# A change to a kernel

A Trainium2 kernel in raw Bass. Each change is traced through the code before it is run; then its result is given, and at the end why.

## The inputs

From the reference program:

~~~python
D_MODEL = 1024
BATCH = 1
SEQ = 1024
DEPTH = 2
N_EVEN = (DEPTH + 1) // 2
N_ODD = DEPTH // 2
MLA_HEADS = 8
MLA_NOPE = 64
MLA_ROPE = 32
MLA_V = 64
MLA_Q_RANK = 256
MLA_KV_RANK = 128
MLA_COLS = MLA_Q_RANK + MLA_KV_RANK + MLA_ROPE
MLA_SCALE = (MLA_NOPE + MLA_ROPE) ** -0.5
Q_BLOCK = 128
GDN_HEADS = 8
GDN_DK = 64
GDN_DV = 64
GDN_CONV = 4
GDN_CHUNK = 64
GDN_QKV = GDN_HEADS * (2 * GDN_DK + GDN_DV)
GDN_COLS = GDN_QKV + 2 * GDN_HEADS + GDN_HEADS * GDN_DV
HY_IN = MLA_COLS + GDN_COLS
HY_MIX = MLA_HEADS * MLA_V + GDN_HEADS * GDN_DV
RET_HEADS = 8
RET_DK = D_MODEL // RET_HEADS
RET_DV = 2 * D_MODEL // RET_HEADS
RET_CHUNK = 128
RET_IN = RET_HEADS * (2 * RET_DK + 2 * RET_DV)
RET_MIX = RET_HEADS * RET_DV
N_GROUPS = 4
EXPERTS_PER_GROUP = 8
N_EXPERTS = N_GROUPS * EXPERTS_PER_GROUP
TOP_K_IN_GROUP = 2
EXPERT_FF = 512
MOE_BLOCK = 128
ROPE_BASE = 10000.0
LN_EPS = 1e-5
RMS_EPS = 1e-6
DEEPNORM_ALPHA = (2.0 * DEPTH) ** 0.25
N_MOD = 6
~~~

The reference program's inputs, by name, type and shape:

~~~text
x: float32 [1, 1024, 1024]
c: float32 [1, 1024]
positions: int32 [1, 1024]
ada_w: float32 [2, 1024, 6144]
ada_b: float32 [2, 6144]
ln_mix_g: float32 [2, 1024]
ln_mix_b: float32 [2, 1024]
ln_ffn_g: float32 [2, 1024]
ln_ffn_b: float32 [2, 1024]
hy_w_in: float32 [1, 1024, 2480]
mla_q_norm: float32 [1, 256]
mla_w_uq: float32 [1, 256, 768]
mla_kv_norm: float32 [1, 128]
mla_w_ukv: float32 [1, 128, 1024]
gdn_conv_w: float32 [1, 4, 1536]
gdn_a_log: float32 [1, 8]
gdn_dt_bias: float32 [1, 8]
gdn_norm: float32 [1, 64]
hy_w_out: float32 [1, 1024, 1024]
ret_w_in: float32 [1, 1024, 6144]
ret_gn_g: float32 [1, 2048]
ret_gn_b: float32 [1, 2048]
ret_w_out: float32 [1, 2048, 1024]
moe_w_group: float32 [2, 1024, 4]
moe_b_group: float32 [2, 4]
moe_w_expert: float32 [2, 1024, 32]
moe_b_expert: float32 [2, 32]
moe_w_gate: float32 [2, 32, 1024, 512]
moe_w_up: float32 [2, 32, 1024, 512]
moe_w_down: float32 [2, 32, 512, 1024]
~~~

## The kernel

This version passes the check below. Parts that the changes do not touch are left out, as marked.

~~~python
import math
from contextlib import ExitStack
import numpy as np
import concourse.bass as bass
from concourse import mybir
from concourse.alu_op_type import AluOpType as ALU
P = 128
D = 1024
T = 1024
NT = T // P
KD = D // P
DEPTH = 2
NMOD = 6
# ... lines 14 to 17 left out
HEADS = 8
# ... lines 19 to 22 left out
GD = 64
# ... lines 24 to 27 left out
RDK, RDV = 128, 256
RET_MIX = HEADS * RDV
NG, EPG = 4, 8
NE = NG * EPG
FF = 512
# ... lines 33 to 36 left out
UNIT = 3
SPARE = 2
# ... lines 39 to 50 left out
class Chain:
    def __init__(self, eng, sem, base=0):
        self.eng, self.sem, self.base, self.n = eng, sem, base, 0
# ... lines 54 to 59 left out
class Program:
    def __init__(self, nc, io):
        self.nc, self.io = nc, io
        self.keep = ExitStack()
        self.stages, self.left, self.cleared = 0, [], []
    def sb(self, ctx, name, shape, dt=F32):
        return ctx.enter_context(self.nc.sbuf_tensor(name, shape, dt))
    def ps(self, ctx, name, shape, dt=F32):
        return ctx.enter_context(self.nc.psum_tensor(name, shape, dt))
    def sems(self, ctx, tag, *names):
        while self.cleared and self.cleared[0][0] < self.stages:
            for h in self.cleared.pop(0)[1]:
                self.nc.release_semaphore(h)
        got = [self.nc.alloc_semaphore(f"{tag}_{n}") for n in names]
        ctx.callback(self.left.extend, got)
        return got
# ... lines 76 to 78 left out
        for _ in range(n):
# ... lines 80 to 87 left out
    def stage(self, ctx):
# ... lines 89 to 92 left out
        return ctx.enter_context(self.nc.Block(no_gpsimd_drain=True))
def ada_panel(io, v, kk):
    layer, m = v // NMOD, v % NMOD
    return io["ada_w"][layer, kk * P:(kk + 1) * P, m * D:(m + 1) * D]
def constants(g, x, hw):
    nc, io = g.nc, g.io
# ... lines 99 to 102 left out
    g.before = g.sb(k, "before", [P, P])
# ... lines 104 to 268 left out
class Turn:
    def __init__(self, g, ctx, tag, layer, which, norm=None):
        self.g, self.norm = g, norm
        self.pt = [g.ps(ctx, f"{tag}_pt{i}", [P, 512]) for i in range(2)]
        self.turned, self.act_out, self.dve_out = g.sems(ctx, tag, "turned", "act_out", "dve_out")
        self.shift, self.scale = g.mod[:, layer, 3 * which, :], g.mod[:, layer, 3 * which + 1, :]
        if norm:
            self.plain = self.shift, self.scale
            self.folded, = g.sems(ctx, tag, "folded")
            self.scale = g.sb(ctx, f"{tag}_scale", [P, KD])[:, :]
            self.shift = g.sb(ctx, f"{tag}_shift", [P, KD])[:, :]
# ... lines 280 to 328 left out
class GatedDelta:
    def __init__(self, g, ctx):
        sb = lambda name, shape: g.sb(ctx, "gd_" + name, shape)
        self.qkvT = sb("qkvT", [P, CT, T])
        self.beta = sb("beta", [P, NT, HEADS])
        self.gcol = sb("gcol", [P, NT, HEADS])
        self.ek = sb("ek", [P, NT, HEADS])
        self.egs = sb("egs", [P, NT, HEADS // 2])
        self.rows_dram = g.nc.dram_tensor("gd_rows", [NT * HEADS, P], F32).ap()
        self.inv_dram = [[g.nc.dram_tensor(f"gd_inv{k}{u}", [P, HEADS * 64], F32).ap() for u in range(2)] for k in range(2)]
        self.low_dram = [g.nc.dram_tensor(f"gd_low{u}", [64, 256], F32).ap() for u in range(2)]
class ConvolveWeights:
    def __init__(self, g, ctx):
        self.w = [ctx.enter_context(g.nc.sbuf_tensor(f"gc_w{u}", [P, KD, P], F32, side="right")) for u in range(2)]
        self.w_in = g.sems(ctx, "gc", "w_in0", "w_in1")
        self.cols = g.io["hy_w_in"][0].rearrange("(k p) n -> p k n", p=P)[:, :, MLA_COLS:MLA_COLS + QKV]
    def load(self, sp, m):
        sp.dma_start(self.w[m % 2][:, :, :], self.cols[:, :, m * P:(m + 1) * P]).then_inc(self.w_in[m % 2], 16)
def gdn_convolve(g, o, d, cw):
    nc, io = g.nc, g.io
    H = HEADS
    NQK = 2 * H * GD // P
    with ExitStack() as ctx:
# ... lines 352 to 354 left out
        rn = [g.sb(ctx, f"gc_rn{u}", [P, T]) for u in range(2)]
# ... lines 356 to 385 left out
        def _(sp):
# ... lines 387 to 409 left out
            sp.dma_start(o.ffn_dram.rearrange("m (n c) -> (m n) c", c=P), o.ffn_rows[:, :]).then_inc(o.ffn_out, 16)
        @block.gpsimd
        def _(pool):
# ... lines 413 to 421 left out
            for t in range(NT):
                gt = o.gate[:, t, :].rearrange("p (h d) -> p h d", d=GD)
                pool.tensor_tensor(gt, gt, bc(onorm[:, :].unsqueeze(1), [P, H, GD]), ALU.mult).then_inc(gained, 1)
# ... lines 425 to 466 left out
        def _(dve):
# ... lines 468 to 508 left out
            def normal(m):
                dve.wait_ge(rnd, m + 1)
                dve.scalar_tensor_tensor(out=d.qkvT[:, m, :], in0=d.qkvT[:, m, :], scalar=GD ** -0.5 if m < NQK // 2 else 1.0,
                                         in1=rn[m % 2][:, :], op0=ALU.mult, op1=ALU.mult).then_inc(normed, 1)
# ... lines 513 to 548 left out
            dve.tensor_copy(o.ffn_rows[:, :], pm[0:2 * KD, 128:256]).then_inc(ffn_kept, 1)
        @block.scalar
        def _(act):
# ... lines 552 to 558 left out
            def roots(m):
                act.wait_ge(ssd, m + 1)
                if m >= 2:
                    act.wait_ge(normed, m - 1)
                act.activation(rn[m % 2][:, :], pn[:, :], ACT.Ln, bias=eps[:, 0:1]).then_inc(lnd, 1)
                act.wait_ge(lnd, m + 1)
                act.activation(rn[m % 2][:, :], rn[m % 2][:, :], ACT.Exp, scale=-0.5).then_inc(rnd, 1)
# ... lines 566 to 580 left out
class HybridWeights:
    def __init__(self, g, ctx):
        self.NA = MLA_COLS + 2 * HEADS
        right = lambda name, n: ctx.enter_context(g.nc.sbuf_tensor("hi_" + name, [P, KD, n], F32, side="right"))
        self.wa, self.wg = right("wa", self.NA), right("wg", HEADS * GD)
        self.w_in, self.gate_w_in = g.sems(ctx, "hi", "w_in", "gate_w_in")
# ... lines 587 to 593 left out
def hybrid_inputs(g, o, hw):
    nc, io = g.nc, g.io
# ... lines 596 to 598 left out
    with ExitStack() as ctx:
# ... lines 600 to 606 left out
        ffn_rows = g.sb(ctx, "hi_ffn_rows", [2 * KD, P])
# ... lines 608 to 628 left out
        def _(sp):
            sp.dma_start(wq[:, :, :], io["mla_w_uq"][0].rearrange("(k p) n -> p k n", p=P)).then_inc(w2_in, 16)
            sp.dma_start(wv[:, :, :], io["mla_w_ukv"][0].rearrange("p (h n) -> p h n", h=HEADS)).then_inc(w2_in, 16)
            for v in range(FIRST, NMOD):
                for kk in range(KD):
                    if v > FIRST:
                        sp.wait_ge(added, (v - FIRST - 1) * KD + kk + 1)
                    sp.dma_start(o.mixT[:, kk, :], ada_panel(io, v, kk)).then_inc(ada_in[kk], 16)
            o.load_keys(sp, io)
            sp.wait_ge(ffn_kept, 1)
            sp.dma_start(ffn_dram.rearrange("m (n c) -> (m n) c", c=P), ffn_rows[:, :]).then_inc(ffn_out, 16)
# ... lines 640 to 712 left out
        def _(act):
            for t in range(NT):
                act.wait_ge(proj, t + 1)
                act.activation(o.gate[:, t, :], pg[t % 2][:, :], ACT.Silu).then_inc(gated, 1)
# ... lines 717 to 738 left out
        def _(dve):
# ... lines 740 to 783 left out
            dve.tensor_copy(ffn_rows[:, :], pq[1][0:2 * KD, 512:512 + P]).then_inc(ffn_kept, 1)
# ... lines 785 to 798 left out
def attention(g, o, cw):
    nc, io = g.nc, g.io
# ... lines 801 to 809 left out
    with ExitStack() as ctx:
# ... lines 811 to 824 left out
        (krok, prepd, kept, qfirst, scored, maxed, probs, turned, pTok, pv, invd, normed, mixd) = g.sems(
            ctx, "at", "krok", "prepd", "kept", "qfirst", "scored", "maxed", "probs", "turned", "pTok",
            "pv", "invd", "normed", "mixd")
# ... lines 828 to 841 left out
        def _(pe):
# ... lines 843 to 869 left out
            def turn(n):
                i = ITEMS[n][1]
                pe.wait_ge(normed, n + 1)
# ... lines 873 to 905 left out
        def _(act):
# ... lines 907 to 924 left out
            def out(s):
                m, i, _ = ITEMS[2 * s]
                act.wait_ge(pv, s + 1)
                act.copy(o.mixT[:, m, i * P:(i + 1) * P], po[:, 0:P]).then_inc(mixd, 1)
# ... lines 929 to 945 left out
        def _(dve):
# ... lines 947 to 950 left out
            def normal(n):
# ... lines 952 to 955 left out
                dve.tensor_scalar(p[n % 2][:, 0:(i + 1) * P], p[n % 2][:, 0:(i + 1) * P], inv[:, n:n + 1], None, ALU.mult)\
                    .then_inc(normed, 1)
# ... lines 958 to 986 left out
def delta_rule(g, o, d):
    nc = g.nc
    H, C, B = HEADS, P, 16
    W = H * GD
    with ExitStack() as ctx:
        sb = lambda name, shape, dt=F32: g.sb(ctx, "dr_" + name, shape, dt)
        ring = lambda name, n, shape: [sb(f"{name}{i}", shape) for i in range(n)]
# ... lines 994 to 997 left out
        kdec, v = ring("kdec", 4, [P, H, GD]), ring("v", 3, [P, H, GD])
# ... lines 999 to 1004 left out
        x = sb("x", [P, H, GD])
        vn = sb("vn", [P, H, GD])
        oss, ors = sb("oss", [P, H]), sb("ors", [P, H])
        y = ring("y", 2, [P, H, GD])
        state = sb("state", [P, H // 2, GD])
# ... lines 1010 to 1153 left out
        def _(pe):
            wait = lambda name, n: pe.wait_ge(S[name], n)
            def quarters(out, left, right):
                for h in range(H):
                    for i in range(2):
                        q = slice(64 * i, 64 * i + 64)
                        mm = pe.matmul(out[q, h * 64:(h + 1) * 64], left[q, h, :], right[q, h, :],
# ... lines 1161 to 1191 left out
            def half_cols(h):
                return slice(h // 2 * GD, (h // 2 + 1) * GD)
# ... lines 1194 to 1215 left out
            def solved_values(r):
                wait("xd", 2 * r + 2)
                wait("s12d", r + 1)
                for h in range(H):
                    for i in range(2):
                        q = slice(64 * i, 64 * i + 64)
                        mm = pe.matmul(bank[7][q, h * GD:(h + 1) * GD], SF[r % 2][:, h, q], x[:, h, :], start=True, stop=True,
# ... lines 1223 to 1293 left out
        def _(act):
# ... lines 1295 to 1304 left out
            def output(r):
                wait("yT", r + 1)
                act.copy(o.mixT[:, 4:8, tok(r)], bank[6][:, :].rearrange("p (m c) -> p m c", c=C)).then_inc(S["mixd"], 1)
# ... lines 1308 to 1360 left out
        def _(dve):
# ... lines 1362 to 1406 left out
            def carried(r):
                wait("kvm", r + 1)
                for m in range(H // 2):
                    ins = dve.scalar_tensor_tensor(out=state[:, m, :], in0=state[:, m, :], scalar=d.egs[:, r, m:m + 1],
                                                   in1=bank[7][:, m * GD:(m + 1) * GD], op0=ALU.mult, op1=ALU.add)
# ... lines 1412 to 1419 left out
            def output_sum(r):
# ... lines 1421 to 1424 left out
                dve.tensor_scalar(oss[:, :], oss[:, :], 1.0 / GD, RMS_EPS, ALU.mult, ALU.add).then_inc(S["ossd"], 1)
            def output_norm(r):
# ... lines 1427 to 1429 left out
                gate = o.gate[:, r, :].rearrange("p (h d) -> p h d", d=GD)
                for i in range(2):
                    for m in range(H // 2):
                        h = 2 * m + i
                        ins = dve.scalar_tensor_tensor(out=y[r % 2][:, h, :], in0=bank[1 + 2 * i][:, m * GD:(m + 1) * GD],
                                                       scalar=ors[:, h:h + 1], in1=gate[:, h, :], op0=ALU.mult, op1=ALU.mult)
# ... lines 1436 to 1447 left out
            for it in TURNS:
# ... lines 1449 to 1460 left out
                    differences(b + 1)
                if valid(r):
                    carried(r)
                    output_sum(r)
                if valid(b):
                    query_products(b)
                if valid(l):
                    updates(l, 1)
# ... lines 1469 to 1479 stand in the diff
        sp.dma_start(self.wk[:, :, :], io["mla_w_ukv"][0].rearrange("p (h n) -> p h n", h=HEADS)[:, :, 0:NOPE])\
            .then_inc(self.wk_in, 16)
    def attention_inputs(self, g, ctx):
        self.latT = g.sb(ctx, "latT", [P, 3, T])
        self.wk = g.sb(ctx, "at_wk", [P, HEADS, NOPE])
        self.wk_in, = g.sems(ctx, "at", "wk_in")
        self.krT = g.sb(ctx, "krT", [ROPE, T])
        self.v = g.sb(ctx, "mla_v", [P, NT, HEADS * VD])
        self.q = g.sb(ctx, "mla_q", [P, NT, HEADS, QD])
class ResidualNorm:
    def __init__(self, g, ctx, tag, x_dram, out_dram, layer, gate, gain, bias, NX, NZ, turn, normed):
        self.NX, self.NZ, self.turn, self.normed = NX, NZ, turn, normed
        self.g, self.x_dram, self.out_dram = g, x_dram, out_dram
        self.gain_row, self.bias_row = gain, bias
        self.gate = g.mod[:, layer, gate, :]
        sb = lambda name, shape: g.sb(ctx, f"{tag}_{name}", shape)
        self.gate_b = sb("gate_b", [P, D])
        self.gain_b = sb("gain_b", [P, D])
        self.bias_b = sb("bias_b", [P, D])
        self.diag = sb("diag", [P, KD, P])
        if normed:
            self.x_gain, self.x_bias = sb("x_gain", [P, D]), sb("x_bias", [P, D])
        self.x = [sb(f"x{i}", [P, D]) for i in range(self.NX)]
        self.z = [sb(f"z{i}", [P, D]) for i in range(self.NZ)]
        self.stats = sb("stats", [P, 2, 2, 6])
        self.mv = sb("mv", [P, NT, 2])
        self.rstd = sb("rstd", [P, NT])
        self.nmr = sb("nmr", [P, NT])
        names = "rows x_rows x_gained x_done diagd gated gatec zmul zsum stat moments rooted rstdd nmrd normed gained done".split()
        self.S = dict(zip(names, g.sems(ctx, tag, *names)))
        self.x_in = g.sems(ctx, tag, *[f"x_in{i}" for i in range(self.NX)])
        self.stored = g.sems(ctx, tag, *[f"stored{i}" for i in range(self.NZ)])
# ... lines 1512 to 1514 left out
    def load_x(self, sp, t):
        if t >= self.NX:
            sp.wait_ge(self.S["zsum"], t - self.NX + 1)
        sp.dma_start(self.x[t % self.NX][:, :], self.x_dram[t * P:(t + 1) * P, :])\
            .then_inc(self.x_in[t % self.NX], 16)
    def store(self, sp, t):
        sp.wait_ge(self.S["done"], t + 1)
        sp.dma_start(self.out_dram[t * P:(t + 1) * P, :], self.z[t % self.NZ][:, :])\
            .then_inc(self.stored[t % self.NZ], 16)
    def first_rows(self, sp):
        if self.normed:
# ... lines 1526 to 1535 stand in the diff
            if t >= 3:
                self.store(sp, t - 3)
        for i in range(self.NZ):
            sp.wait_ge(self.stored[i], 16 * len(range(i, NT, self.NZ)))
    def gate_diag(self, dve):
        for kk in range(KD):
            dve.tensor_scalar(self.diag[:, kk, :], self.g.ident[:, :], self.gate[:, kk:kk + 1], None, ALU.mult)\
                .then_inc(self.S["diagd"], 1)
# ... lines 1544 to 1552 left out
    def vector(self, dve, ready, y, beside):
        self.turn.fold(dve)
        for t in range(NT):
# ... lines 1556 to 1559 left out
            if self.normed:
# ... lines 1561 to 1565 left out
    def sum_and_moments(self, dve, t, y, ready):
# ... lines 1567 to 1572 left out
        for n, cols in enumerate([slice(0, D)] if t < NT - 1 else [slice(0, 512), slice(512, D)]):
# ... lines 1574 to 1576 left out
            if self.normed:
# ... lines 1578 to 1614 left out
    def scalar(self, act):
        S = self.S
        for t in range(NT):
# ... lines 1618 to 1623 left out
            act.activation(z[:, :], z[:, :], ACT.Identity, bias=self.nmr[:, t:t + 1],
                           scale=self.rstd[:, t:t + 1]).then_inc(S["normed"], 1)
    def tensor(self, pe, t):
        pe.wait_ge(self.S["normed"], t + 1)
        self.turn.tensor(pe, t, self.z[t % self.NZ])
class Router:
    N = NG + NE
    def __init__(self, g, ctx, tag, layer):
        self.g, self.io, self.layer = g, g.io, layer
        right = lambda name, shape: ctx.enter_context(g.nc.sbuf_tensor(f"{tag}_{name}", shape, F32, side="right"))
        self.w, self.bias = right("w", [P, KD, self.N]), right("bias", [P, self.N])
        self.L = right("L", [P, NT, self.N])
        self.w_in, self.b_in, self.sums, self.copied_first, self.copied, self.back, self.done = g.sems(
            ctx, tag, "w_in", "b_in", "sums", "copied_first", "copied", "back", "done")
    def loads(self, sp):
        io, layer = self.io, self.layer
        sp.dma_start(self.bias[:, 0:NG], io["moe_b_group"][layer].partition_broadcast(P)).then_inc(self.b_in, 16)
        sp.dma_start(self.bias[:, NG:self.N], io["moe_b_expert"][layer].partition_broadcast(P)).then_inc(self.b_in, 16)
        with self.g.nc.allow_non_contiguous_dma(reason="the group logits' weights, 16 bytes a row"):
            sp.dma_start(self.w[:, :, 0:NG], io["moe_w_group"][layer].rearrange("(k p) n -> p k n", p=P))\
                .then_inc(self.w_in, 16)
            sp.dma_start(self.w[:, :, NG:self.N], io["moe_w_expert"][layer].rearrange("(k p) n -> p k n", p=P))\
# ... lines 1646 to 1682 left out
                           start=True, stop=True, skip_group_check=True)
        mm.then_inc(self.back, 1)
    def add_bias(self, dve, n, bank):
        first, count = self.BATCHES[n]
        if n == 0:
            dve.wait_ge(self.b_in, 32)
        dve.wait_ge(self.back, n + 1)
        halves = bank[:, :].rearrange("p (h c) -> p h c", h=2)[:, :, first * self.N:(first + count) * self.N]
# ... lines 1691 to 1700 stand in the diff
        turn = Turn(g, ctx, f"{tag}t", layer, 1, norm=(layer, 2 + layer))
        rn = ResidualNorm(g, ctx, tag, x_dram, out_dram, layer, 2, io["ln_mix_g"][layer], io["ln_mix_b"][layer],
                          NX=16 // nk + 1, NZ=16 // nk + 2, turn=turn, normed=normed)
        ws = g.sb(ctx, f"{tag}_w", [P, nk, D])
        py = [g.ps(ctx, f"{tag}_py{i}", [P, D]) for i in range(3)]
        logit_rows = rn.diag[:, :, :].rearrange("n k p -> n (k p)")
        proj, = g.sems(ctx, tag, "proj")
        w_in = g.sems(ctx, tag, *[f"w_in{i}" for i in range(nk // 4)])
        block = g.stage(ctx)
        wr = w.rearrange("(k p) n -> p k n", p=P)
        early, late, back = py[2], py[0], (py[1], py[2], py[1])
        def load_tile(eng, t):
            if t >= HELD:
                eng.wait_ge(proj, t - HELD + 1)
            eng.dma_start(tiles[:, t % HELD, :, :].rearrange("p k c -> p (k c)"), mix_dram[t]).then_inc(tile_in[t], 16)
        def rows_of(kk, t):
            return mixT[:, kk, t * P:(t + 1) * P] if mix_dram is None else tiles[:, t % HELD, kk, :]
        @block.sync
        def _(sp):
            if mix_dram is not None:
                load_tile(sp, 0)
            for c in range(nk // 4):
                sp.dma_start(ws[:, 4 * c:4 * c + 4, :], wr[:, 4 * c:4 * c + 4, :]).then_inc(w_in[c], 16)
# ... lines 1724 to 1730 stand in the diff
            rn.gate_rows(pe, py[2])
            g.keep_warm(pe, py[1][:, 0:512], 2 if mix_dram is None else 5)
            for t in range(NT):
                if t == 2:
                    pe.wait_ge(rn.S["gatec"], 1)
                if t >= 3:
                    pe.wait_ge(rn.S["zmul"], t - 2)
                if mix_dram is not None:
                    pe.wait_ge(tile_in[t], 16)
                products = [(kk, half) for kk in range(nk) for half in range(2)]
                if t == NT - 1:
                    products.sort(key=lambda p: p[1])
                for n, (kk, half) in enumerate(products):
                    if t and n == (10 if t < NT - 1 else nk):
                        rn.tensor(pe, t - 1)
                    if t == 0 and half == 0 and kk % 4 == 0:
                        pe.wait_ge(w_in[kk // 4], 16)
                    mm = pe.matmul(py[t % 3][:, half * 512:(half + 1) * 512], rows_of(kk, t),
                                   ws[:, kk, half * 512:(half + 1) * 512], start=(kk == 0), stop=(kk == nk - 1))
                    if t == NT - 1 and n == nk - 1:
                        mm.then_inc(proj, 1)
                mm.then_inc(proj, 1)
            pe.wait_ge(rn.S["zmul"], NT - 2)
            router.sum_batch(pe, 0, early, rn.turn)
            rn.tensor(pe, NT - 1)
            pe.wait_ge(rn.S["zmul"], NT + 1)
            router.turn_batch(pe, 0, back[0], logit_rows)
            router.sum_batch(pe, 1, early, rn.turn)
            router.sum_batch(pe, 2, late, rn.turn)
            router.turn_batch(pe, 1, back[1], logit_rows)
            router.turn_batch(pe, 2, back[2], logit_rows)
        @block.vector
        def _(dve):
            def first_logits():
                for h in range(2):
                    router.copy_half(dve, dve.tensor_copy, 0, h, logit_rows, early)
            rn.gate_diag(dve)
            rn.vector(dve, proj, py, first_logits)
            router.add_bias(dve, 0, back[0])
            rn.finish_rows(dve, NT - 1)
            router.add_bias(dve, 1, back[1])
            router.add_bias(dve, 2, back[2])
        @block.scalar
        def _(act):
# ... lines 1775 to 1782 stand in the diff
                for h in range(2):
                    router.copy_half(act, act.copy, n, h, logit_rows, bank)
class RetentionWeights:
    def __init__(self, g, ctx):
        self.last_row = ctx.enter_context(g.nc.sbuf_tensor("ret_last_row", [P, D], F32, side="right"))
        self.w = [ctx.enter_context(g.nc.sbuf_tensor(f"ret_w{u}", [P, KD, 2 * RDK + 2 * RDV], F32, side="right"))
                  for u in range(2)]
        *self.w_in, self.last_stored = g.sems(ctx, "ret", "w_in0", "w_in1", "last_stored")
        w_dram = g.io["ret_w_in"][0].rearrange("(k p) n -> p k n", p=P)
        self.parts = []
        at = off = 0
        for width in (RDK, RDK, RDV, RDV):
            cols = w_dram[:, :, at:at + HEADS * width].rearrange("p k (h n) -> p k h n", n=width)
            self.parts.append((off, width, cols))
            at += HEADS * width
            off += width
# ... lines 1799 to 1804 left out
def retention(g, mix_dram, rw):
    nc, io = g.nc, g.io
# ... lines 1807 to 1810 left out
    HK = RDK // 2
# ... lines 1812 to 1815 left out
    with ExitStack() as ctx:
        sb = lambda name, shape, dt=F32: g.sb(ctx, f"ret_{name}", shape, dt)
# ... lines 1818 to 1851 left out
        before = lambda s: max(s, 0)
        after = lambda s: s + 1
# ... lines 1854 to 1864 left out
        def _(sp):
            for s in range(STEPS):
# ... lines 1867 to 1871 left out
                sp.dma_start(mix_dram[t][:, h * RDV:(h + 1) * RDV], zT[s % 4][:, :]).then_inc(stored[s % 4], 16)
# ... lines 1873 to 2036 left out
        def _(act):
# ... lines 2038 to 2059 left out
            def take_gate(s):
                act.wait_ge(S["c22" if s % 2 else "c12"], s // 2 + 1)
                gate = proj[s % 4][:, G0:W]
                act.activation(gate, gate, ACT.Silu).then_inc(S["gated"], 1)
# ... lines 2064 to 2097 left out
        def _(dve):
# ... lines 2099 to 2109 left out
            def rope(s):
# ... lines 2111 to 2116 left out
                x1, x2 = x[:, :, 0:HK], x[:, :, HK:RDK]
                ta, tb = tmp[0][:, :, :], tmp[1][:, :, :]
                ch.mark(dve.tensor_tensor(ta, x1, cos, ALU.mult))
                ch.do(dve.tensor_tensor(tb, x2, sin, ALU.mult))
                ch.do(dve.tensor_tensor(out[:, :, 0:HK], ta, tb, ALU.subtract))
                ch.mark(dve.tensor_tensor(ta, x1, sin, ALU.mult))
                ch.do(dve.tensor_tensor(tb, x2, cos, ALU.mult))
# ... lines 2124 to 2203 left out
class Routing:
    def __init__(self, g, ctx, tag):
        self.weight = g.sb(ctx, f"{tag}_weight", [P, NT, 2])
        self.gate = g.sb(ctx, f"{tag}_gate", [P, D // 2])
        self.gate4 = g.sb(ctx, f"{tag}_gate4", [P, D // 4])
        self.xg = [g.sb(ctx, f"{tag}_xg{u}", [P, SETS, D // 4]) for u in range(UNIT)]
        self.x_in = g.sems(ctx, tag, *[f"x_in{u}" for u in range(UNIT)])
        self.dest = g.sb(ctx, f"{tag}_dest", [P, 2, NBLK], I32)
        self.token = g.sb(ctx, f"{tag}_token", [P, SETS, NBLK + UNIT], I32)
        self.full = g.sb(ctx, f"{tag}_full", [1, NBLK], I32)
        self.expert = g.sb(ctx, f"{tag}_expert", [1, NBLK], I32)
        self.used = g.sb(ctx, f"{tag}_used", [1, 2], I32)
    def gather(self, pool, u, places, x_dram):
        quarters = x_dram.rearrange("t (c n) -> (t c) n", c=4)
# ... lines 2218 to 2221 left out
    def gather_first(self, pool, x_dram):
        self.gather(pool, SPARE % UNIT, lambda j: self.token[:, j, SPARE:SPARE + 1], x_dram)
def route(g, tag, r, layer, ew, L, x_dram):
    nc, io = g.nc, g.io
    BIG = 99.0
    NH = 4
    with ExitStack() as ctx:
        sb = lambda name, shape, dt=F32: g.sb(ctx, f"{tag}_{name}", shape, dt)
# ... lines 2230 to 2252 left out
        NX = NBLK - SPARE - NE
# ... lines 2254 to 2268 left out
        def _(sp):
            ew.first_loads(sp)
        @block.gpsimd
        def _(pool):
# ... lines 2273 to 2278 left out
            pool.memset(B[:, :, :, 0:SPARE], 0.0).then_inc(S["zeroed"], 1)
            pool.memset(bes[:, 0:SPARE], 0.0).then_inc(S["zeroed"], 1)
# ... lines 2281 to 2283 left out
            r.gather_first(pool, x_dram)
        @block.tensor
        def _(pe):
# ... lines 2287 to 2308 left out
            for c in range(4):
                mm = pe.matmul(pgate4[c * REST:(c + 1) * REST, 0:D // 4], g.ones[:, 0:REST], diag[:, 2 * c:2 * c + 2, :],
# ... lines 2311 to 2321 left out
        def _(act):
# ... lines 2323 to 2326 left out
            for b in range(UNIT):
                act.activation(r.xg[b][:, :, :].rearrange("p j n -> p (j n)"), bc(g.ones[:, 0:1], [P, SETS * D // 4]), ACT.Copy,
                               scale=0.0).then_inc(S["blanked"], 1)
            for kk in range(KD):
                ins = act.activation(diag[:, kk, :], g.ident[:, :], ACT.Copy, scale=g.mod[:, layer, 5, kk:kk + 1])
            ins.then_inc(S["diagd"], 1)
            act.wait_ge(S["gated"], 1)
            act.copy(r.gate[:, :], pgate[:, :]).then_inc(S["gatec"], 1)
            act.copy(r.gate4[:, :], pgate4[:, 0:D // 4]).then_inc(S["gatec"], 1)
        @block.vector
        def _(dve):
            ch = Chain(dve, S["steps"])
            tt = lambda out, a, b, op: ch.do(dve.tensor_tensor(out, a, b, op))
            ts = lambda out, a, s1, s2, op0, op1=None: ch.do(
                dve.tensor_scalar(out, a, s1, s2, op0, op1) if op1 is not None else dve.tensor_scalar(out, a, s1, s2, op0))
# ... lines 2342 to 2396 left out
            dve.tensor_tensor(B[:, :, :, SPARE:NBLK].rearrange("p k t n -> p (k t) n"),
                              bc(iota[:, 0:NBLK - SPARE].unsqueeze(1), [P, 2 * NT, NBLK - SPARE]),
                              bc(flat(hi[:, :, :]).unsqueeze(2), [P, 2 * NT, NBLK - SPARE]), ALU.is_equal).then_inc(S["hit"], 1)
# ... lines 2400 to 2414 left out
            red(bes[:, NE + SPARE:NBLK], be[:, :, :], ALU.add)
# ... lines 2416 to 2418 left out
            ts(r.full[:, :], pk[LOW:LOW + 1, 0:NBLK], 0.5, None, ALU.is_gt)
            ch.do(dve.tensor_copy(bes[:, SPARE:NE + SPARE], iota[0:1, 0:NE]))
            ts(bes[:, NE + SPARE:NBLK], bes[:, NE + SPARE:NBLK], float(NE - 1), None, ALU.min)
            ch.do(dve.tensor_copy(r.expert[:, :], bes[:, :]))
            for i in range(2):
                ts(usf[:, i:i + 1], cum[0:1, NE - 1:NE], float((NE + SPARE, (SPARE + STEADY) // UNIT)[i]), None, ALU.add)
            ch.do(dve.tensor_copy(r.used[:, :], usf[:, :]))
            dve.wait_ge(S["dealt"], 1)
# ... lines 2427 to 2441 stand in the diff
        sp.dma_start(self.gu[u][:, 1, :, :], one(self.up_w[bass.ds(e, 1)])).then_inc(self.gu_in[u], 16)
# ... lines 2443 to 2458 stand in the diff
    FH, DH = FF // 2, D // 2
    FQ, DQ = FF // 4, D // 4
    shift, scale = g.ffn_mod[:, layer, 0, :], g.ffn_mod[:, layer, 1, :]
    with ExitStack() as ctx:
        sb = lambda name, shape, dt=F32: g.sb(ctx, f"{tag}_{name}", shape, dt)
        idx = [sb(f"idx{u}", [P, SETS], I32) for u in range(UNIT)]
        didx = [sb(f"didx{u}", [P, 2], I32) for u in range(UNIT)]
        xg = r.xg
# ... lines 2467 to 2480 left out
        STARTING = [(m, u) for m in range(FIRST_UNITS) for u in range(UNIT) if m * UNIT + u >= SPARE]
        LAST_UNIT = (SPARE + STEADY) // UNIT - 1
        END = (LAST_UNIT, UNIT - 1)
        TAIL = SPARE + STEADY
# ... lines 2485 to 2491 left out
        def nth(m, u):
            return m * UNIT + u - (SPARE - 1)
        def held(m, u):
            return m + 1 if u >= SPARE else m
        def tail_nth(p):
            return p - (SPARE - 1)
        def tail_held(p):
            return p - (TAIL - LAST_UNIT - 1)
        def following(m, u):
# ... lines 2501 to 2506 left out
        def _(sp):
            def gate_up_weights(m, u, e):
                sp.wait_ge(S["gu_a"], nth(m, u) - UNIT)
                sp.wait_ge(S["gu_b"], nth(m, u) - UNIT)
                ew.load_gu(sp, u, e)
            def down_weights(m, u, e):
                sp.wait_ge(S["down_a"], nth(m, u) - UNIT)
                sp.wait_ge(S["down_b"], nth(m, u) - UNIT)
                ew.load_d(sp, u, e)
            sp.wait_ge(slots["x_in"][SPARE % UNIT], 16 * SETS)
            ew.second_loads(sp)
# ... lines 2518 to 2527 left out
            with sp.Fori(TAIL, places_end(sp)) as p:
                e = sp.value_load(r.expert[0:1, bass.ds(p, 1)], min_val=0, max_val=NE - 1)
                sp.wait_ge(S["gu_free"], tail_held(p) - 1)
                ew.load_gu(sp, 0, e)
                sp.wait_ge(S["d_free"], tail_held(p) - 1)
                ew.load_d(sp, 0, e)
        @block.gpsimd
        def _(pool):
            tk = r.token[:, :, :].rearrange("p j (m u) -> p m u j", u=UNIT)
            def rows_in(u):
                pool.sem_inc(S["asked"], 1)
                r.gather(pool, u, lambda j: idx[u][:, j:j + 1], x_dram)
# ... lines 2540 to 2576 left out
            for s in range(SPARE + 1, SPARE + UNIT):
                r.gather(pool, s % UNIT, lambda j: r.token[:, j, s:s + 1], x_dram)
            for m in range(1, 3):
                for u in range(UNIT):
                    if m * UNIT + u >= SPARE + UNIT:
# ... lines 2582 to 2594 left out
        def _(pe):
            def gate_up_low(u):
                for kk in range(KD):
                    for n in range(2):
                        for q in range(4):
                            mm = pe.matmul(pgu[0][q * REST:(q + 1) * REST, n * 2 * FQ:(n + 1) * 2 * FQ],
                                           xT[u][:, kk, n * REST:(n + 1) * REST],
                                           ew.gu[u][:, :, kk, q * FQ:(q + 1) * FQ], start=(kk == 0 and n == 0),
                                           stop=(kk == KD - 1), skip_group_check=True)
                return mm
            def gate_up_rest(u):
                for kk in range(KD):
                    for q in range(4):
                        mm = pe.matmul(pgu[1][q * REST:(q + 1) * REST, 0:2 * FQ], xT[u][:, kk, LOW:CAP],
                                       ew.gu[u][:, :, kk, q * FQ:(q + 1) * FQ], start=(kk == 0),
                                       stop=(kk == KD - 1), skip_group_check=True)
                return mm
            def down_low(u):
                for k in range(KF):
                    for h in range(2):
                        mm = pe.matmul(pd[0][h * LOW:(h + 1) * LOW, :], hidT[0][:, k, :],
                                       ew.d[u][:, k, h * DH:(h + 1) * DH], start=(k == 0), stop=(k == KF - 1),
                                       skip_group_check=True)
                return mm
            def down_rest(u):
                for k in range(KF):
                    for q in range(4):
                        mm = pe.matmul(pd[1][q * REST:(q + 1) * REST, 0:DQ], hidT[1][:, k, :],
                                       ew.d[u][:, k, q * DQ:(q + 1) * DQ], start=(k == 0), stop=(k == KF - 1),
                                       skip_group_check=True)
                return mm
            def downs(u, landed, n, second):
                pe.wait_ge(ew.d_in[u], landed * 16)
# ... lines 2628 to 2638 left out
            def low_gates(u, landed, n):
                pe.wait_ge(ew.gu_in[u], landed * 32)
# ... lines 2641 to 2649 left out
            def block_of(m, u, prior=None, first=False):
                mb, ub = preceding(m, u)
                low_gates(u, held(m, u), nth(m, u))
                if prior is None and not first:
# ... lines 2654 to 2675 left out
        def _(act):
# ... lines 2677 to 2691 left out
            def block_of(m, u):
                take(following(m, u)[1], nth(*following(m, u)))
# ... lines 2694 to 2708 left out
        def _(dve):
# ... lines 2710 to 2730 left out
            def gate_rows(u, used, n):
                reach(dve, slots["stored"][u], (used - 1) * 32)
                for s, (down, done, width) in enumerate((("down_a", "ya", DH), ("down_b", "yb", DQ))):
# ... lines 2734 to 2736 left out
                    dve.tensor_tensor(y[u][s][:, :], pd[s][:, 0:width], (r.gate if s == 0 else r.gate4)[:, :], ALU.mult)\
                        .then_inc(S[done], 1)
            def block_of(m, u, first=False):
                mf, uf = following(m, u)
# ... lines 2741 to 2761 left out
def combine(g, tag, r, y_dram, x_dram, out_dram, layer, ahead=None):
    nc, io = g.nc, g.io
    NR, NB = 4, 3
    with ExitStack() as ctx:
        sb = lambda name, shape: g.sb(ctx, f"{tag}_{name}", shape)
        if not ahead:
            gain_b, bias_b = sb("gain_b", [P, D]), sb("bias_b", [P, D])
        x = [sb(f"x{b}", [P, D]) for b in range(NR)]
        rows = [[sb(f"r{k}_{b}", [P, D]) for b in range(NR)] for k in range(2)]
        z = [sb(f"z{b}", [P, D]) for b in range(NR - 1)] + [ahead.last_row if ahead else sb("z_last", [P, D])]
# ... lines 2772 to 2775 left out
        py = [g.ps(ctx, f"{tag}_py{i}", [P, D]) for i in range(NB)]
        turn = Turn(g, ctx, f"{tag}t", layer + 1, 0, norm=(4, 5)) if ahead else None
        names = "vec_in weighed summed added stat moments rooted rstdd nmrd normed done".split()
# ... lines 2779 to 2781 left out
        stored = stored + ([ahead.last_stored] if ahead else g.sems(ctx, tag, "stored_last"))
# ... lines 2783 to 2785 left out
        def _(sp):
            for t in range(NT):
# ... lines 2788 to 2794 left out
                sp.dma_start(x[t % NR][:, :], x_dram[t * P:(t + 1) * P, :]).then_inc(r_in[t % NR], 16)
                if t == 1 and not ahead:
                    sp.dma_start(gain_b[:, :], io["ln_ffn_g"][layer].partition_broadcast(P)).then_inc(S["vec_in"], 16)
                    sp.dma_start(bias_b[:, :], io["ln_ffn_b"][layer].partition_broadcast(P)).then_inc(S["vec_in"], 16)
            if ahead:
                ahead.first_loads(sp)
        @block.tensor
        def _(pe):
            g.keep_warm(pe, py[2][:, 0:512], 11)
            pe.wait_ge(S["weighed"], 2 * NT + 1)
            for t in range(NT):
                pe.wait_ge(r_in[t % NR], 48 * (t // NR + 1))
                if t >= NB:
                    pe.wait_ge(S["normed"], t - NB + 1)
# ... lines 2809 to 2816 left out
                if turn and t:
                    pe.wait_ge(S["normed"], t)
                    turn.tensor(pe, t - 1, z[(t - 1) % NR])
            if turn:
                g.keep_warm(pe, py[(NT - 2) % NB][:, 0:512], 3)
                pe.wait_ge(S["normed"], NT)
                turn.tensor(pe, NT - 1, z[(NT - 1) % NR])
        @block.vector
        def _(dve):
# ... lines 2826 to 2854 left out
            def finish(t):
# ... lines 2856 to 2858 left out
                dve.scalar_tensor_tensor(out=out, in0=py[t % NB][:, :], scalar=mv[:, t, 0:1], in1=gain_b[:, :],
                                         op0=ALU.subtract, op1=ALU.mult).then_inc(S["normed"], 1)
                dve.wait_ge(S["normed"], t + 1)
# ... lines 2862 to 2877 left out
        def _(act):
            for n in range(NT + 1):
# ... lines 2880 to 2884 left out
                if turn and n < NT:
                    act.wait_ge(S["nmrd"], n + 1)
                    if n >= NR:
                        act.wait_ge(stored[n % NR], 16 * (n // NR))
                        act.wait_ge(turn.turned, 2 * (n - NR + 1))
                    act.activation(z[n % NR][:, :], py[n % NB][:, :], ACT.Identity, bias=nmr[:, n:n + 1],
                                   scale=rstd[:, n:n + 1]).then_inc(S["normed"], 1)
        @block.gpsimd
        def _(pool):
            for t in range(NT):
                pool.wait_ge(S["normed" if turn else "done"], t + 1)
# ... lines 2896 to 2909 stand in the diff
def turned_rows(g, ctx, tag):
    g.hT = ctx.enter_context(g.nc.sbuf_tensor(f"hT_{tag}", [P, KD, T], F32, side="right"))
def build(nc, io, out):
    g = Program(nc, io)
# ... lines 2914 to 2920 stand in the diff
    with g.keep:
        xctx = ExitStack()
        turned_rows(g, mix0, "mix0")
        hybrid_w = ExitStack()
        hw = HybridWeights(g, hybrid_w)
        g.xin = xctx.enter_context(nc.sbuf_tensor("m0_xin", [P, NT, D], F32, side="right"))
        g.x_in, = g.sems(xctx, "m0", "x_all")
        constants(g, x, hw)
# ... lines 2929 to 2935 stand in the diff
                hybrid_w.close()
                convolve_w = ExitStack()
                cw = ConvolveWeights(g, convolve_w)
                attention(g, o, cw)
            with ExitStack() as ctx:
                d = GatedDelta(g, ctx)
                gdn_convolve(g, o, d, cw)
# ... lines 2943 to 2963 stand in the diff
        "mla_q_norm", "mla_w_uq", "mla_kv_norm", "mla_w_ukv", "gdn_conv_w", "gdn_a_log", "gdn_dt_bias", "gdn_norm",
        "hy_w_out", "ret_w_in", "ret_gn_g", "ret_gn_b", "ret_w_out", "moe_w_group", "moe_b_group", "moe_w_expert",
        "moe_b_expert", "moe_w_gate", "moe_w_up", "moe_w_down"]
def kernel(**inputs):
    import numpy as _np
    import concourse.bacc as _bacc
    from concourse import mybir as _mybir
    from concourse.bass_utils import run_bass_kernel_spmd as _run
    nc = _bacc.Bacc("TRN2", target_bir_lowering=False, num_devices=1)
    arrays, io = {}, {}
    for name in _INS:
        a = _np.ascontiguousarray(inputs[name])
        arrays[f"in_{name}_dram"] = a
        io[name] = nc.dram_tensor(f"in_{name}_dram", a.shape, _mybir.dt.from_np(a.dtype), kind="ExternalInput").ap()
    out = nc.dram_tensor("out_0_dram", (1, T, D), _mybir.dt.float32, kind="ExternalOutput").ap()
# ... lines 2979 to 2981 left out
~~~

## The check

Each version is built for the chip and then run in the instruction-level simulator with its race detector on. The run must end, and the outputs must be finite and agree with the reference within bounds. A version can fail by a data race, a semaphore race, a deadlock, NaN or inf, wrong values, a read of memory that it has not written, or a refusal by the build. The simulator fills memory that was never written with NaN and refuses most reads of bytes that still belong to an earlier tile.

## Change 1, to the kernel above

~~~diff
--- before.py
+++ after.py
@@ -1469,11 +1469,11 @@
                 if valid(b):
                     keys(b)
 class Hybrid:
-    def __init__(self, g, ctx):
+    def __init__(self, g, ctx, until_delta):
         self.mixT = g.sb(ctx, "mixT0", [P, KD, T])
-        self.ab = g.sb(ctx, "gdn_ab", [P, NT, 2 * HEADS])
-        self.gate = g.sb(ctx, "gdn_gate", [P, NT, HEADS * GD])
-        self.ffn_rows = g.sb(ctx, "ffn1_rows", [2 * KD, P])
+        self.ab = g.sb(until_delta, "gdn_ab", [P, NT, 2 * HEADS])
+        self.gate = g.sb(until_delta, "gdn_gate", [P, NT, HEADS * GD])
+        self.ffn_rows = g.sb(until_delta, "ffn1_rows", [2 * KD, P])
         self.ffn_dram = g.nc.dram_tensor("ffn1_rows_dram", [2, D], F32).ap()
         self.ffn_out, self.ffn_in = g.sems(ctx, "ffn1", "out", "in")
     def load_keys(self, sp, io):
@@ -1526,10 +1526,14 @@
             for out, row in zip((self.x_gain, self.x_bias), self.normed):
                 sp.dma_start(out[:, :], row.partition_broadcast(P)).then_inc(self.S["x_rows"], 16)
         self.load_x(sp, 0)
-    def traffic(self, sp, router):
+    def traffic(self, sp, router, expert_weights, load_tile):
         for t in range(NT + 3):
             if 0 < t < NT:
                 self.load_x(sp, t)
+            if load_tile and 0 < t < NT - 1:
+                load_tile(sp, t + 1)
+            if t == 4:
+                expert_weights.early_loads(sp)
             if t == 1:
                 self.load_rows(sp)
                 router.loads(sp)
@@ -1691,10 +1695,10 @@
         dve.tensor_tensor(self.L[:, first:first + 2 * count, :].rearrange("p (h i) n -> p h i n", h=2),
                           halves.rearrange("p h (i n) -> p h i n", n=self.N),
                           bc(self.bias[:, :].unsqueeze(1).unsqueeze(1), [P, 2, count, self.N]), ALU.add)            .then_inc(self.done, 1)
-def mix_out(g, tag, mixT, nk, w, x_dram, out_dram, layer, router, mix_dram=None, normed=None):
+def mix_out(g, tag, mixT, nk, w, x_dram, out_dram, layer, router, ew, mix_dram=None, normed=None):
     nc, io = g.nc, g.io
     with ExitStack() as ctx:
-        HELD = NT - 1
+        HELD = 3
         if mix_dram is not None:
             tiles = g.sb(ctx, f"{tag}_tiles", [P, HELD, nk, P])
             tile_in = g.sems(ctx, tag, *[f"tile_in{t}" for t in range(NT)])
@@ -1724,7 +1728,7 @@
             rn.first_rows(sp)
             if mix_dram is not None:
                 load_tile(sp, 1)
-            rn.traffic(sp, router)
+            rn.traffic(sp, router, ew, load_tile if mix_dram is not None else None)
         @block.tensor
         def _(pe):
             g.keep_warm(pe, py[1][:, 0:512], 2 if mix_dram is None else 4)
@@ -1775,8 +1779,6 @@
             rn.gate_copy(act, py[2])
             if mix_dram is not None:
                 act.wait_ge(w_in[nk // 4 - 1], 16)
-                for t in range(2, NT):
-                    load_tile(act, t)
             rn.scalar(act)
             rn.turn.scalar(act, NT - 1, g.columns(NT - 1))
             for n, bank in ((1, early), (2, late)):
@@ -2427,15 +2429,26 @@
             ts(r.dest[:, 0, :], pl[:, 0:NBLK], 2.0, g.low_half[:, 0:1], ALU.mult, ALU.add)
             ts(r.dest[:, 1, :], pl[:, NBLK:2 * NBLK], 4.0, g.quarter[:, 0:1], ALU.mult, ALU.add)
 class ExpertWeights:
-    def __init__(self, g, ctx, tag, layer):
+    def __init__(self, g, early, tag, layer, with_down):
         io = g.io
-        self.gu = [g.sb(ctx, f"{tag}_gu{u}", [P, 2, KD, FF]) for u in range(UNIT)]
-        self.d = [g.sb(ctx, f"{tag}_d{u}", [P, FF // P, D]) for u in range(UNIT)]
-        self.gu_in = g.sems(ctx, tag, *[f"gu_in{u}" for u in range(UNIT)])
-        self.d_in = g.sems(ctx, tag, *[f"d_in{u}" for u in range(UNIT)])
+        self.g, self.tag, self.with_down = g, tag, with_down
+        FU = SPARE % UNIT
+        right = lambda name, shape: early.enter_context(g.nc.sbuf_tensor(f"{tag}_{name}", shape, F32, side="right"))
+        self.gu, self.d = [None] * UNIT, [None] * UNIT
+        self.gu[FU] = right(f"gu{FU}", [P, 2, KD, FF])
+        if with_down:
+            self.d[FU] = right(f"d{FU}", [P, FF // P, D])
+        self.gu_in = g.sems(early, tag, *[f"gu_in{u}" for u in range(UNIT)])
+        self.d_in = g.sems(early, tag, *[f"d_in{u}" for u in range(UNIT)])
         self.gate_w = io["moe_w_gate"][layer].rearrange("e (p k) f -> e p k f", p=P)
         self.up_w = io["moe_w_up"][layer].rearrange("e (p k) f -> e p k f", p=P)
         self.down_w = io["moe_w_down"][layer].rearrange("e (p k) n -> e p k n", p=P)
+    def other_buffers(self, ctx):
+        for u in range(UNIT):
+            if self.gu[u] is None:
+                self.gu[u] = self.g.sb(ctx, f"{self.tag}_gu{u}", [P, 2, KD, FF])
+            if self.d[u] is None:
+                self.d[u] = self.g.sb(ctx, f"{self.tag}_d{u}", [P, FF // P, D])
     def load_gu(self, sp, u, e):
         one = lambda ap: ap.rearrange("a p k n -> (a p) k n")
         sp.dma_start(self.gu[u][:, 0, :, :], one(self.gate_w[bass.ds(e, 1)])).then_inc(self.gu_in[u], 16)
@@ -2443,16 +2456,21 @@
     def load_d(self, sp, u, e):
         sp.dma_start(self.d[u][:, :, :], self.down_w[bass.ds(e, 1)].rearrange("a p k n -> (a p) k n"))\
             .then_inc(self.d_in[u], 16)
+    def early_loads(self, sp):
+        self.load_gu(sp, SPARE % UNIT, 0)
+        if self.with_down:
+            self.load_d(sp, SPARE % UNIT, 0)
     def first_loads(self, sp):
-        for n in range(2):
-            self.load_gu(sp, (n + SPARE) % UNIT, n)
-            if n == 0:
-                self.load_d(sp, (n + SPARE) % UNIT, n)
+        if not self.with_down:
+            self.load_d(sp, SPARE % UNIT, 0)
+        self.load_gu(sp, (1 + SPARE) % UNIT, 1)
+        self.load_d(sp, (1 + SPARE) % UNIT, 1)
+        if self.with_down:
+            self.load_gu(sp, (2 + SPARE) % UNIT, 2)
     def second_loads(self, sp):
-        for n in range(1, UNIT):
-            if n > 1:
-                self.load_gu(sp, (n + SPARE) % UNIT, n)
-            self.load_d(sp, (n + SPARE) % UNIT, n)
+        if not self.with_down:
+            self.load_gu(sp, (2 + SPARE) % UNIT, 2)
+        self.load_d(sp, (2 + SPARE) % UNIT, 2)
 def experts(g, tag, r, ew, x_dram, y_dram, layer):
     nc, io = g.nc, g.io
     KF = FF // P
@@ -2896,14 +2914,15 @@
                 pool.dma_start(out_dram[t * P:(t + 1) * P, :], z[t % NR][:, :]).then_inc(stored[t % NR], 16)
             for b in range(NR - 1 if ahead else NR):
                 pool.wait_ge(stored[b], 16 * (NT // NR))
-def moe(g, tag, x_dram, out_dram, layer, logits, router, following=None):
+def moe(g, tag, x_dram, out_dram, layer, logits, router, early, ew, following=None):
     with ExitStack() as ctx:
         r = Routing(g, ctx, tag)
         with ExitStack() as ectx:
-            ew = ExpertWeights(g, ectx, f"{tag}w", layer)
+            ew.other_buffers(ectx)
             route(g, f"{tag}r", r, layer, ew, router.L, x_dram)
             logits.close()
             experts(g, f"{tag}e", r, ew, x_dram, g.y_dram, layer)
+        early.close()
         ahead = following() if following else None
         combine(g, f"{tag}c", r, g.y_dram, x_dram, out_dram, layer, ahead)
     return ahead
@@ -2914,7 +2933,7 @@
     x = io["x"].rearrange("b s d -> (b s) d")
     x1, x2, x3 = (nc.dram_tensor(n, [T, D], F32).ap() for n in ("x1", "x2", "x3"))
     g.y_dram = nc.dram_tensor("expert_rows", [PAIRS, D], F32).ap()
-    mix0, ffn0, mix1, ffn1, logits0, logits1 = (ExitStack() for _ in range(6))
+    mix0, ffn0, mix1, ffn1, logits0, logits1, early0, early1 = (ExitStack() for _ in range(8))
     def retention_ahead():
         turned_rows(g, mix1, "mix1")
         return RetentionWeights(g, mix1)
@@ -2929,7 +2948,8 @@
         with ExitStack() as mixer:
             modulate(g, "m0", 0, 0)
             xctx.close()
-            o = Hybrid(g, mixer)
+            until_delta = ExitStack()
+            o = Hybrid(g, mixer, until_delta)
             with ExitStack() as ctx:
                 o.attention_inputs(g, ctx)
                 hybrid_inputs(g, o, hw)
@@ -2943,21 +2963,24 @@
                 convolve_w.close()
                 mix0.close()
                 delta_rule(g, o, d)
+            until_delta.close()
+            ew = ExpertWeights(g, early0, "f0w", 0, True)
             router = Router(g, logits0, "f0l", 0)
             turned_rows(g, ffn0, "ffn0")
-            mix_out(g, "mo0", o.mixT, KD, io["hy_w_out"][0], x, x1, 0, router)
+            mix_out(g, "mo0", o.mixT, KD, io["hy_w_out"][0], x, x1, 0, router, ew)
         ffn0.close()
-        ahead = moe(g, "f0", x1, x2, 0, logits0, router, retention_ahead)
+        ahead = moe(g, "f0", x1, x2, 0, logits0, router, early0, ew, retention_ahead)
         with ExitStack() as mixer:
             mix_dram = nc.dram_tensor("mix1", [NT, P, RET_MIX], F32).ap()
             retention(g, mix_dram, ahead)
             mix1.close()
+            ew = ExpertWeights(g, early1, "f1w", 1, False)
             router = Router(g, logits1, "f1l", 1)
             turned_rows(g, ffn1, "ffn1")
-            mix_out(g, "mo1", None, RET_MIX // P, io["ret_w_out"][0], x2, x3, 1, router, mix_dram,
+            mix_out(g, "mo1", None, RET_MIX // P, io["ret_w_out"][0], x2, x3, 1, router, ew, mix_dram,
                     (io["ln_ffn_g"][0], io["ln_ffn_b"][0]))
         ffn1.close()
-        moe(g, "f1", x3, out.rearrange("b s d -> (b s) d"), 1, logits1, router)
+        moe(g, "f1", x3, out.rearrange("b s d -> (b s) d"), 1, logits1, router, early1, ew)
     g.clear_left()
     nc.all_engine_barrier()
 _INS = ["x", "c", "positions", "ada_w", "ada_b", "ln_mix_g", "ln_mix_b", "ln_ffn_g", "ln_ffn_b", "hy_w_in",
~~~

### Trace

1. Hunks in order.
 - `Hybrid`: `ab`, `gate`, `ffn_rows` move to the stack `until_delta`; `mixT` and the semaphores stay in `mixer`.
 - `traffic`: gains `load_tile(sp, t + 1)` for 0 < t < 7 and `early_loads` at t = 4.
 - `mix_out`: takes `ew`; `HELD` goes from 7 to 3; tiles 2 to 7 leave ACT for SP.
 - `ExpertWeights`: `gu[2]` (and `d[2]` in layer 0) go on the right side, the rest through `other_buffers`. `first_loads` and `second_loads` are redistributed.
 - `moe`: takes `early` and `ew`, and closes `early` after the experts.
 - `build`: creates `early0`, `early1`, `until_delta` and places the closes.

2. Left-side stack order. The left allocations run `mixT0`, then `ab`, `gate`, `ffn_rows`, then the attention or delta tensors in `ctx`. Both `with` blocks end before `until_delta.close()`, so the three tensors are the newest live ones when freed. `mix_out` receives only `o.mixT`, and `o.gate` is last printed as a read in `output_norm` of `delta_rule`, a finished stage.

3. Could the DMA that reads `o.ffn_rows` still run when its bytes are reused? The store in `gdn_convolve` increments `o.ffn_out`. The wait on `ffn_out` stands in left-out lines. `mix_out` has no `o`, so the reload of `ffn_dram` guarded by it must be in `gdn_convolve` or `delta_rule`, both ahead of the close. No printed line shows a fault here.

4. Right-side stack order. At the creation of `ew` in layer 0, `xctx`, `hybrid_w`, `convolve_w` and `mix0` are all closed. The order is then `gu2`, `d2`, router tensors, `hT_ffn0`. Closing goes `ffn0`, `logits.close()`, `early.close()`, the exact reverse. `following()` allocates `mix1` only after `early.close()`. Layer 1 creates `gu2` after `mix1.close()`, when retention's stage is over. The order holds.

5. Space in layer 1's `mix_out`. Before, tiles took 7 × 16 × 128 × 4 = 57,344 bytes; now 3 × 8,192 = 24,576. The saving is 32,768. `gu2` takes 2 × 8 × 512 × 4 = 32,768. The sum is unchanged to the byte, which explains `HELD = 3` and `with_down=False`.

6. Space in layer 0's `mix_out`, in KiB: `mixT0` 32, `ws` 32, gate/gain/bias 12, `diag` 4, x 3 × 4 = 12, z 4 × 4 = 16, `gu2` 32, `d2` 16, router 2.4, `hT` 32. That is about 190.4. Layer 1's same list is 24 + 64 + 12 + 4 + 8 + 8 + 12 + 32 + 32 + 2.4 = 198.4, which the passing code already fits beside the same `g.keep` tensors. Layer 0 is 8 KiB below it. In `moe` the same six buffers exist as before, only on two sides.

7. Tile slots with `HELD = 3`. `load_tile(t)` waits `proj >= t - 2` for t ≥ 3 and writes slot t % 3. Tile 3 goes to slot 0 after proj 1, so tile 0's last matmul is complete. Tile 5 goes to slot 2 after proj 3. Tile 7 goes to slot 1 after proj 5, so tile 4 is done. Could `proj` reach a value early? Tiles 0 to 6 give one increment each on the final `mm`; only tile 7 gives two, after any of these waits. The Trainium skill's TensorE page says matmuls complete in program order, so the last one covers all reads of the slot. `rows_of` uses the same `HELD` in the modulus, and each tile has its own `tile_in[t]` at 16.

8. Are all tiles loaded exactly once? Tiles 0 and 1 come before `traffic`; t = 1..6 gives tiles 2..7. ACT's loop is gone; its wait on `w_in` stays and is met by SP's first loads. No PE wait lost its producer.

9. Can the single SP queue deadlock? NX = 2, NZ = 3 in layer 1.
 - t = 1: `load_x(1)` and tile 2 need no wait; the rows and router loads follow.
 - t = 2: `load_x(2)` waits zsum 1, tile 3 waits proj 1. Of SP's loads the two need only tile 0, x 0, `ws` and the rows, all already issued.
 - t = 3: zsum 2, proj 2, then store(0) waits done 1. Tiles up to 4 and x up to 3 are issued by then.
 - t = 6: zsum 5, proj 5 (tile 4, issued at t = 3), then store(3) waits done 4.
 - t = 7: zsum 6 (tile 5, issued at t = 4), store(4).
 A z slot for row t needs store(t - 3), issued in iteration t, whose earlier waits concern rows up to t - 2 only. The new tile wait, proj ≥ t - 1, also concerns rows up to t - 2, which the `zsum` wait in front already implies. No cycle forms.

10. Early loads. At t = 4 SP issues `load_gu(sp, 2, 0)`: two DMAs, `gu_in[2]` to 32. Layer 0 adds `d_in[2]` to 16. Nothing else uses those bytes during `mix_out`, since their own stack `early` is still open. The semaphores live in `early`, so no clear of left semaphores reaches them before the experts finish.

11. Load counts per slot. Layer 0: early gives gu2 and d2 (expert 0); first gives gu0, d0 (expert 1) and gu1 (expert 2); second gives d1 (expert 2). Layer 1: early gives gu2; first gives d2, gu0, d0; second gives gu1, d1. Each slot is filled once with the same expert as before. `held(0, 2)` = 1 gives waits 32 and 16; for `held(1, 0)` and `held(1, 1)`, also 1, the same values hold.

12. Do names exist before use? `early_loads` touches only index 2, non-None in both layers for `gu`; `d[2]` is touched only under `with_down`. `other_buffers` fills the rest before `route` calls `first_loads`. `bass.ds(0, 1)` with a constant was already used by the old `first_loads`.

13. A DMA may cross the end of a stage, as the early ones do. Its readers wait on its own semaphore: `pe.wait_ge(ew.gu_in[u], landed * 32)`. The DMA page's rule, that only the full count means landed, is kept, since 32 is both DMAs complete.

14. Weighing. The riskiest new access is the write of tile t into slot t % 3 while PE runs; `eng.wait_ge(proj, t - HELD + 1)` closes it. The next is space, closed by the byte balance of step 5. What remains is the hidden `ffn_out` wait and the semaphore total, neither of which shows a fault in printed lines. The forecast is a pass.

Verdict before the run: it passes the check (chance of passing: 89 in 100).

### Result

The version passed the check. It also gave the right result on a Trainium2 chip.

## Why change 1 passed

A near version deadlocked:

~~~text
DeadlockException: Deadlock detected!
simulate(): machine quiescent with 46 timeline(s) still parked — deadlock:
  core 0 I-18410: parked on SemWait { wait: SyncWait { sync_type: semaphore, id: 187, ant_name: Some("mo1_zsum"), wait_mode: sem_ge_imm, wait_value: Some(2), wait_reg: None }, receive_overhead_ns: 0 }
  core 0 I-18503: parked on SemWait { wait: SyncWait { sync_type: semaphore, id: 228, ant_name: Some("mo1_normed"), wait_mode: sem_ge_imm, wait_value: Some(1), wait_reg: None }, receive_overhead_ns: 29 }
[cut]
~~~

From that version to this one (the hunks that bear on the fault; 3 others are left out):

~~~diff
--- before.py
+++ after.py
@@ -1527,8 +1527,10 @@
                 sp.dma_start(out[:, :], row.partition_broadcast(P)).then_inc(self.S["x_rows"], 16)
         self.load_x(sp, 0)
-    def traffic(self, sp, router, expert_weights):
+    def traffic(self, sp, router, expert_weights, load_tile):
         for t in range(NT + 3):
             if 0 < t < NT:
                 self.load_x(sp, t)
+            if load_tile and 0 < t < NT - 1:
+                load_tile(sp, t + 1)
             if t == 4:
                 expert_weights.early_loads(sp)
@@ -1727,5 +1729,5 @@
             if mix_dram is not None:
                 load_tile(sp, 1)
-            rn.traffic(sp, router, ew)
+            rn.traffic(sp, router, ew, load_tile if mix_dram is not None else None)
         @block.tensor
         def _(pe):
@@ -1778,6 +1780,4 @@
             if mix_dram is not None:
                 act.wait_ge(w_in[nk // 4 - 1], 16)
-                for t in range(2, NT):
-                    load_tile(act, t)
             rn.scalar(act)
             rn.turn.scalar(act, NT - 1, g.columns(NT - 1))
~~~

In `mo1`, with `HELD = 3`, `load_tile` for tile 4 waits `proj >= 2`. PE completes tile 1 only after `rn.tensor(pe, t - 1)`, placed at n == 10, whose `pe.wait_ge(self.S["normed"], t + 1)` needs `normed` at 1. Only `rn.scalar(act)` supplies that in this layer.

The near version ran `for t in range(2, NT): load_tile(act, t)` on ACT before `rn.scalar(act)`. Tile 2 had no wait and tile 3 needed `proj` 1, but tile 4 needed `proj` 2. ACT therefore could not reach the normalisation that PE needed to give `proj` 2. The message shows `mo1_normed` at 1 (I-18503), likely PE, and `mo1_zsum` at 2 (I-18410), likely SP's `load_x(3)`, since 3 - 2 + 1 = 2. ACT's own entry is not among the printed ones.

This version issues those tiles from SP with `load_tile(sp, t + 1)`, so ACT goes from the `w_in` wait straight to `rn.scalar(act)`. SP can wait there safely: in iteration t the tile wait is `proj >= t - 1` and the preceding `load_x` wait is `zsum >= t - 1`, both about rows up to t - 2, whose inputs are already issued. The rule that decides it is the program order of waits on one engine, read from the code.

The trace in hindsight. Step 9 decided it, by running SP's waits for t = 1, 2, 3, 6 and 7 and giving the general case; its values recount correctly, and so do step 7's slots and the sums of 190.4 and 198.4 KiB. Steps 8 and 9 leave unsaid what moving the loop off ACT achieves: with the loop left on ACT and `HELD = 3`, PE's `normed` wait inside tile 1 would depend on ACT passing tile 4's `proj` wait. Step 14 ranks slot reuse first, while the near version's run shows queue placement as the sharper risk. Step 3 rested on a left-out `ffn_out` wait, and step 6 could not form the full total. The pass settles both for the simulator; the correct run on the chip supports the result there.

To carry over. When a ring of buffers is made shorter and its reload waits on consumption, check whether the engine that issues the reload must later, in its own program order, produce something the consumer needs first.
